# A change to a kernel

A Trainium2 kernel in raw Bass. Each change is traced through the code before it is run; then its result is given, and at the end why.

## The inputs

From the reference program:

~~~python
D_MODEL = 1024
BATCH = 1
SEQ = 256
DEPTH = 1
N_MEM = 256
EPS = 1e-6
NEG = -1e30
A_HEADS = 16
A_HEAD_DIM = 64
A_WIDTH = A_HEADS * A_HEAD_DIM
MOBA_BLOCK = 256
MOBA_TOPK = 3
MOBA_Q_CHUNK = 32
ROPE_THETA = 10000.0
B_HEADS = 8
B_KEY_DIM = 128
B_VAL_DIM = D_MODEL // B_HEADS
B_KEY_WIDTH = B_HEADS * B_KEY_DIM
B_VAL_WIDTH = B_HEADS * B_VAL_DIM
HGRN_CHUNK = 64
X_HEADS = 4
X_HEAD_DIM = D_MODEL // X_HEADS
FFN_HIDDEN = ((8 * D_MODEL + 3 * 256 - 1) // (3 * 256)) * 256
IN_WIDTHS = (A_WIDTH, A_WIDTH, A_WIDTH, B_KEY_WIDTH, B_KEY_WIDTH, B_VAL_WIDTH, B_VAL_WIDTH, D_MODEL, D_MODEL)
IN_WIDTH = A_WIDTH * 3 + B_KEY_WIDTH * 2 + B_VAL_WIDTH * 2 + D_MODEL * 2
DEPTH_2 = 2
CTX_LEN = 256
GRID_W = 64
N_MIXERS = 2
N_LAYERS_A = (DEPTH_2 + 1) // 2
N_LAYERS_B = DEPTH_2 // 2
BRANCH_WIDTH = D_MODEL
DA_HEAD_DIM = 64
DA_HEADS = BRANCH_WIDTH // (2 * DA_HEAD_DIM)
DA_QK_WIDTH = DA_HEADS * 2 * DA_HEAD_DIM
DA_IN_WIDTH = 2 * DA_QK_WIDTH + 2 * BRANCH_WIDTH
def setup_inputs(seed=0):
    out = dict(first_inputs(seed))
    for name, value in second_inputs(seed + 1).items():
        if name != "x":
            out[name + "_2"] = value
    return out
def setup_inputs(seed=0):
    import zlib
    import numpy as np
    out = dict(_drawn_inputs(seed))
    spreads = {}
    factors = {'norm_mix_g': 5.298,
     'hgrn_lb_logits': 2.695,
     'hgrn_norm_g': 7.691,
     'norm_x_g': 8.0,
     'norm_mem_g': 8.0,
     'norm_ffn_g': 3.948,
     'final_norm_g': 2.808,
     'ada_b_2': 2.678,
     'post_g_2': 2.721,
     'a_subln_g_2': 3.35,
     'b_qk_g_2': 8.0}
    for name, (base, spread) in spreads.items():
        noise = np.random.default_rng([zlib.crc32(name.encode()), seed]).standard_normal(out[name].shape)
        drawn = base * np.exp(spread * noise) if base else spread * noise
        out[name] = __import__('jax').numpy.asarray(drawn.astype(out[name].dtype))
    for name, factor in factors.items():
        out[name] = (out[name] * factor).astype(out[name].dtype)
    return out
~~~

## The kernel

This version passes the check below. Parts that the changes do not touch are left out, as marked.

~~~python
import math
from contextlib import ExitStack
import numpy as np
import concourse.bass as bass
from concourse import mybir
F32 = mybir.dt.float32
F32R = mybir.dt.float32r
I32 = mybir.dt.int32
U32 = mybir.dt.uint32
ALU = mybir.AluOpType
ACT = mybir.ActivationFunctionType
AX_X = mybir.AxisListType.X
P = 128
T = 256
D = 1024
DT = D // P
# ... lines 17 to 43 left out
RAW, HL, LOOK = 7, 4, 3
NLIN = 3
def program(nc, dram, out_dram):
    ctx = ExitStack()
    with ctx:
# ... lines 49 to 58 left out
        w_hi = place("w_hi", [P, HL, DT * P], F32R)
        w_lo = place("w_lo", [P, HL, DT * P], F32R)
# ... lines 61 to 88 left out
        Q, K = slab("Q", 3, [DT, T]), slab("K", 4, [DT, T])
# ... lines 90 to 107 left out
        X2, XC = slab("X2", 0, [DT, T]), slab("XC", 1, [DT, T])
        WH, WL = slab("WH", 12, [2, DT, T], F32R), slab("WL", 3, [2, DT, T], F32R)
# ... lines 110 to 112 left out
        Q2, K2 = slab("Q2", 10, [DT, 2 * T]), slab("K2", 8, [DT, 2 * T])
        V2 = slab("V2", 6, [4, D])
# ... lines 115 to 125 left out
        lin = [psum(f"lin{i}") for i in range(NLIN)]
# ... lines 127 to 133 left out
        w_hi_ready, w_lo_ready = sem("w_hi_ready"), sem("w_lo_ready")
# ... lines 135 to 137 left out
        lin_out = [sem(f"lin_out{i}") for i in range(NLIN)]
# ... lines 139 to 149 left out
        op_hi, op_ready = sem("op_hi"), sem("op_ready")
        u_ready = sem("u_ready")
        res_ready = sem("res_ready")
        half_done = sem("half_done")
# ... lines 154 to 171 left out
        steps = []
        tiles = []
        n_lin = [0]
        n_split = [0]
        n_z = [0]
        rot_uses = []
        stage_last = {}
        lin_of = {}
        pending = []
        defer = [False]
# ... lines 182 to 188 stand in the diff
                while k < kts and part != 1:
                    n = min(DT, kts - k)
                    tile = {"stage": stage, "t": tt, "k": k, "n": n, "kind": kind, "i": len(tiles)}
                    tile["s"] = n_split[0]
                    n_split[0] += 1
                    tiles.append(tile)
                    pieces.append(tile)
                    k += n
            g = n_lin[0]
            n_lin[0] += 1
            stage_last[stage] = g
            slot = len(rot_uses)
            if evac[0] == "silu":
                rot_uses.append(("lin", g + 1))
                n_gate[0] += 1
            elif evac[0] == "zgate":
                n_z[0] += 1
                rot_uses.append(("z", n_z[0]))
            if part == 0:
# ... lines 208 to 214 stand in the diff
                s["sq"] = new_sq(evac[3], 0, None, width // P, 1)
                lin_sq[0] = s["sq"]
            s["later"] = defer[0]
            steps.append(("lin", s))
            lin_of[stage, t] = g
            if defer[0]:
                pending.append(s)
        def together(stage, ts):
            members = [s for kind, s in steps if kind == "lin" and (s["stage"], s["t"]) in [(stage, t) for t in ts]]
            members = members[-len(ts):]
            for s in members:
                s["members"] = members
        def operand(H, L, wide=False, ops=None):
            return {"H": H, "L": L, "wide": wide, "ops": ops}
        def new_norm(n_in, W, bank=None):
            n = n_norm[0]
            n_norm[0] += 1
            return {"n": n, "inv": 1.0 / n_in, "w": W, "bank": bank or sum_bank, "own": bank is not None}
        def new_sq(N, k, src, tts, K):
# ... lines 234 to 237 left out
            return {"N": N, "k": k, "src": src, "tts": tts, "K": K, "m": m}
# ... lines 239 to 244 left out
        def own_sums():
            while own_late:
                steps.append(("sqmm", own_late.pop(0)))
        def sq_step(N, k, src, K=DT, after=None, kind="sq"):
            s = new_sq(N, k, src, N["w"] // P, K)
            s["after"] = after
            s["pos"] = n_split[0]
            if kind == "sq":
                steps.append(("sq", s))
                return
            if k:
                steps.append(("sqmm", N["late"]))
            N["late"] = s
            steps.append(("sqa", s))
        def rt_step(N):
            if "late" in N:
                steps.append(("sqmm", N["late"]))
            steps.append(("rt", {"N": N, "n": N["n"], "tts": N["w"] // P}))
        def bc_step(N):
            N["r"] = n_bc[0]
            n_bc[0] += 1
            steps.append(("bc", {"N": N, "n": N["n"], "r": N["r"], "tts": N["w"] // P, "w": N["w"]}))
        def bc_with(N):
            lin_s = steps[-1][1]
            bc_step(N)
            lin_s["bc"] = steps.pop()[1]
        def gain_step(k, src, gain, H, L, after=None, pos=None):
            n_op[0] += 1
# ... lines 273 to 275 left out
        def shift_step(N, layer, st, src, H, L, pos=None):
            first = n_op[0]
            n_op[0] += DT
            n_hi[0] += DT
            for k in range(0, DT, 2):
                steps.append(("shift", {"N": N, "layer": layer, "st": st, "src": src, "H": H, "L": L, "op0": first,
                                        "hi0": n_hi[0] - DT, "u0": n_u[0], "pos": n_split[0] if pos is None else pos,
                                        "k0": k}))
            n_u[0] += DT
# ... lines 285 to 291 left out
        n_norm, n_sq, n_bc, n_op, n_hi, n_u, n_res, n_gate, n_half = ([0] for _ in range(9))
# ... lines 293 to 311 left out
                    tile = {"stage": "ada", "t": n, "k": 0, "n": DT, "kind": "ada", "i": len(tiles), "a": n}
# ... lines 313 to 317 left out
        def ada_turn(g):
            steps.append(("adaturn", {"g": g}))
# ... lines 320 to 362 left out
        ops = []
# ... lines 364 to 369 left out
        def feat8(stage, op, evac, width=T, kts=DT, fill=None):
# ... lines 371 to 426 left out
        def fill_w():
            gate_pieces()
            for _ in range(3):
                if todo:
                    n, t, ev, feat = todo.pop(0)
# ... lines 432 to 443 left out
        ops = []
# ... lines 445 to 470 left out
        for i in range(2 * ROUNDS):
# ... lines 472 to 480 left out
            if kv:
                n, t, ev, feat = kv.pop(0)
# ... lines 483 to 500 left out
        ops = []
        for pr, N in enumerate(hg_norms):
# ... lines 503 to 516 left out
        def residual(stage, op, kts, gain, H, L, beside=None, ada_each=0):
            N = new_norm(D, T)
            ops = []
# ... lines 520 to 540 left out
        def q_x():
            lin_step("q_x", q_todo.pop(0), DT, True, op3, T, ("R", QX, N3))
# ... lines 543 to 545 left out
        def head_x(h):
# ... lines 547 to 554 left out
            return {"units": [u], "blocks": [(0, 0), (128, 256), (256, 128), (384, 384)], "out": (0, 128), "pv": pv,
                    "copies": [(slice(0, 512), probsT, slice(0, 512))], "first": True, "last": True,
                    "evac": ("split", [(CH[:, 2 * h + dv, :], CL[:, 2 * h + dv, :], slice(dv * 256, dv * 256 + 256))
# ... lines 558 to 563 left out
        N4, op4 = residual("wo_x", operand(CH, CL), DT, "norm_ffn", NH, NL)
        steps.append(("silu_c", {}))
        NP = [new_norm(D, T), new_norm(D, T)]
        for t in range(FT):
            if 2 <= t < 2 + 2 * DT:
                ada_some(1)
            if t == 2 + DT + 1:
                ada_turn(0)
            elif t == 2 + 2 * DT + 1:
                ada_turn(1)
            def gate():
                lin_step("gate", t, DT, True, op4, T, ("silu", None, N4))
            def up():
                lin_step("up", t, DT, True, op4, T, ("up", None, N4))
# ... lines 578 to 582 left out
            if 4 <= t < 4 + DT:
                sq_step(NP[1], t - 4, XC[:, t - 4, :], DT, "ctx", "late")
            elif t == 4 + DT:
                rt_step(NP[1])
        ops_c = []
        ffn_done = n_split[0]
        ctx_pieces = []
        def ctx_norm(t):
            if t == 0:
                bc_step(NP[1])
                at = len(steps)
                shift_step(NP[1], 0, 1, XC, WH, WL, ffn_done)
                ops_c.extend(n_op[0] - DT + k + 1 for k in range(DT))
                ctx_pieces.extend(steps[at:])
                del steps[at:]
            elif ctx_pieces:
# ... lines 599 to 616 stand in the diff
            lin_step(stage, t, DT, True, W2, 2 * T, ("act", dst))
# ... lines 618 to 628 stand in the diff
        assert ada_at[0] == DT * ADA_GROUPS
        combo_da, unit_da = len(combos), len(units)
        def head_da(h):
            made = []
            vh = [V2[:, i, h * 128:h * 128 + 128] for i in range(4)]
            for part in range(3):
                us = []
                for s in range(2):
                    qq = Q2[64 * s:64 * s + 64, h, :]
                    kk_ = K2[64 * s:64 * s + 64, h, :]
                    if part < 2:
                        segs = [(0, 512, None)]
                        mm = [(0, 512, qq[:, part * 128:part * 128 + 128], kk_, True, True)]
# ... lines 642 to 646 left out
                if part < 2:
                    blocks = [(kt * 128, kt * 128) for kt in range(4)]
                    copies = [(slice(0, 512), wideT[h % 2][:, :, part * 128:part * 128 + 128], None)]
# ... lines 650 to 653 left out
                if part == 2:
# ... lines 655 to 657 left out
                made.append({"units": us, "blocks": blocks, "out": (0, 128), "pv": pv, "copies": copies, "head": h,
                             "first": True, "last": True, "evac": ("copy", Q2[:, h, :], 512), "need_v": h // 2 * 2})
# ... lines 660 to 663 left out
        def sub_norm(h):
            N = new_norm(P, 512)
            sub.append(N)
            sq_step(N, 0, Q2[:, h, :], 1, ("heads", heads_before + h + 1), "late")
        def sub_apply(h):
            bc_step(sub[h])
            n_res[0] += 1
            steps.append(("headn", {"N": sub[h], "dst": Q2[:, h, :], "gain": ("subln", 0), "res_n": n_res[0],
                                    "heads": heads_before + h + 1}))
        z_early = []
        def gate_early(t):
            z_early.append(t)
            lin_step("z_2", t, DT, True, W2, 2 * T, ("act", K2))
        def fill_da():
            h, part = divmod(fills[0], 3)
            fills[0] += 1
            if part == 1 and h >= 1:
                sub_norm(h - 1)
            elif part == 2 and h >= 1:
                rt_step(sub[h - 1])
            nxt = h + 1
            if part == 0 and nxt < DA_HEADS:
                rope_2(Q2, nxt)
# ... lines 687 to 701 left out
        def gate_half(st, t):
            half = slice(st * T, (st + 1) * T)
# ... lines 704 to 720 left out
        def out_half(st, t):
            half = slice(st * T, (st + 1) * T)
# ... lines 723 to 727 left out
        def add_y(st, k):
            res = XC if st else X2
# ... lines 730 to 762 left out
        for t, N in enumerate(q_norms):
# ... lines 764 to 794 left out
        for part in range(2):
# ... lines 796 to 821 left out
        def fill_gq():
            t, part = divmod(fills_3[0], 2)
# ... lines 824 to 847 left out
        splits = [t for t in tiles if t["kind"] == "split"]
        assert n_norm[0] <= 40
        done_groups = seen_rt = seen_bc = seen_c = 0
        for kind, s in steps:
# ... lines 852 to 866 left out
        def after_lin(eng, g):
            for b in range(NLIN):
                uses = len(range(b, g + 1, NLIN))
                if uses:
                    eng.wait_ge(lin_out[b], uses)
        def lin_done(eng, s):
            if s["part"] == 0:
                eng.wait_ge(half_done, s["half"])
            else:
                eng.wait_ge(w_used, s["pos"])
        def source_ready(eng, after, first):
# ... lines 878 to 889 left out
            elif after[0] == "heads":
                eng.wait_ge(heads_out, after[1])
        def half_views(i):
            grp, r = divmod(i, ROUNDS)
            half = 1 << (r - 1)
            cutv = lambda a: a.rearrange("p h (b c) -> p (h b) c", c=2 * half)
            hs = slice(4 * grp, 4 * grp + 4)
            return half, cutv(decF[:, :, :]), cutv(decB[:, :, :]), cutv(qb[:, hs, :]), cutv(kh[:, hs, :]), \
# ... lines 898 to 902 left out
        def rot_free(eng, slot):
            if slot >= 2:
                kind, n = rot_uses[slot - 2]
                if kind == "rope":
                    eng.wait_ge(roped, n)
                elif kind == "z":
                    eng.wait_ge(gate_used, n)
                else:
                    eng.wait_ge(lin_out[n % NLIN], n // NLIN + 1)
        block = ctx.enter_context(nc.Block())
        @block.sync
        def _(sp):
# ... lines 915 to 919 left out
            def load(tile):
                i = tile["i"]
                if i >= RAW:
                    old = tiles[i - RAW]
                    if old["kind"] == "split":
                        sp.wait_ge(w_hi_ready, old["s"] + 1)
                        sp.wait_ge(w_lo_ready, old["s"] + 1)
# ... lines 927 to 929 left out
                sp.dma_start(raw[:, i % RAW, 0:n], dram[tile["stage"]][tile["t"], :, tile["k"] * P:tile["k"] * P + n])\
# ... lines 931 to 933 left out
            for k in range(0, DT, 2):
                sp.wait_ge(res_ready, last_res - DT + k + 2)
                sp.dma_start(out_dram[:, k:k + 2, :], X2[:, k:k + 2, :]).then_inc(stored, 16)
            sp.wait_ge(stored, 16 * DT // 2)
        @block.tensor
        def _(pe):
            seen_op = []
            def setup(s):
                pe.wait_ge(tables, 2)
                pe.wait_ge(ms_ready, 1)
                nc.tensor.matmul(sum_bank[:, 0:2], ones[0:64, :], lamt[0:64, 0:2], start=True, stop=True)\
                    .then_inc(tables_pe, 1)
            begun = []
            def linear(s):
# ... lines 948 to 960 stand in the diff
                if g >= NLIN:
                    pe.wait_ge(lin_out[g % NLIN], g // NLIN)
                if s["stage"] in ("br_attn", "wo_x"):
                    pe.wait_ge(heads_out, s["groups"])
                if s["stage"] == "w_out":
                    after_lin(pe, stage_last["br_hgrn"])
                if s["stage"] == "ffn_out":
                    after_lin(pe, stage_last["up"])
                op, W = s["op"], s["w"]
                H, L, wide = op["H"], op["L"], op["wide"]
                new = op["ops"] is not None and op not in seen_op
                if new:
                    seen_op.append(op)
                two_streams = len(H.shape) == 4
                def moving(X, k):
                    return (X[:, :, k, :] if wide else X[:, 0, k, :]) if two_streams else X[:, k, :]
                def tokens(X, k, tt):
                    if two_streams:
                        return X[:, tt // 2, k, tt % 2 * P:(tt % 2 + 1) * P]
                    return X[:, k, tt * P:(tt + 1) * P]
                for tile in s["pieces"]:
                    pe.wait_ge(w_hi_ready, tile["s"] + 1)
                    pe.wait_ge(w_lo_ready, tile["s"] + 1)
                    slot = tile["s"] % HL
                    if not s["feat"]:
                        continue
                    for k in range(tile["n"]) if ks is None else ks:
                        wh = w_hi[:, slot, k * P:(k + 1) * P]
                        wl = w_lo[:, slot, k * P:(k + 1) * P]
                        kk = tile["k"] + k
                        first, final = kk == 0, kk == s["kts"] - 1
                        if new:
                            pe.wait_ge(op_ready, op["ops"][kk])
                        if "gates" in s:
                            pe.wait_ge(gate_used, s["gates"] + kk + 1)
                        nc.tensor.matmul(bank[:, 0:W], wh, moving(H, kk), start=first, stop=False)
                        nc.tensor.matmul(bank[:, 0:W], wh, moving(L, kk), start=False, stop=False)
                        last = nc.tensor.matmul(bank[:, 0:W], wl, moving(H, kk), start=False, stop=final)
                    if ks is None or ks[-1] == DT - 1:
                        last.then_inc(w_used, 1)
                if s["feat"]:
                    return
                slot = s["first_slot"]
# ... lines 1004 to 1010 stand in the diff
                    o = bank[:, tt % 2 * 2 * P:(tt % 2 + 1) * 2 * P]
                    for k in range(DT):
                        wh = w_hi[:, slot:slot + 2, k * P:(k + 1) * P]
                        wl = w_lo[:, slot:slot + 2, k * P:(k + 1) * P]
                        xh, xl = tokens(H, k, tt), tokens(L, k, tt)
                        nc.tensor.matmul(o, xh, wh, start=(k == 0), stop=False)
                        nc.tensor.matmul(o, xh, wl, start=False, stop=False)
                        last = nc.tensor.matmul(o, xl, wh, start=False, stop=(k == DT - 1))
                if s["part"] == 0:
                    last.then_inc(half_done, 1)
                else:
                    last.then_inc(w_used, 2)
            def side_by_side(members):
# ... lines 1024 to 1033 stand in the diff
                def moving(X, k):
                    if len(X.shape) == 4:
                        return X[:, :, k, :] if wide else X[:, 0, k, :]
                    return X[:, k, :]
                for k in range(DT):
                    if op["ops"] is not None:
                        pe.wait_ge(op_ready, op["ops"][k])
                    if "gates" in first:
                        pe.wait_ge(gate_used, first["gates"] + k + 1)
                    for s in members:
                        slot = s["pieces"][0]["s"] % HL
                        bank = lin[s["g"] % NLIN]
                        wh = w_hi[:, slot, k * P:(k + 1) * P]
                        wl = w_lo[:, slot, k * P:(k + 1) * P]
                        nc.tensor.matmul(bank[:, 0:W], wh, moving(H, k), start=k == 0, stop=False)
                        nc.tensor.matmul(bank[:, 0:W], wh, moving(L, k), start=False, stop=False)
                        last = nc.tensor.matmul(bank[:, 0:W], wl, moving(H, k), start=False, stop=k == DT - 1)
                        if k == DT - 1:
                            last.then_inc(w_used, 1)
            def adamm(s):
# ... lines 1054 to 1056 left out
                for half, tile in enumerate(s["pair"]):
                    landed(pe, tile)
                for half, tile in enumerate(s["pair"]):
                    for b in range(2):
                        r0 = 32 * (2 * half + b)
                        last = nc.tensor.matmul(ada_bank[s["g"]][r0:r0 + 32, :], silu_c[:, s["k"], :],
                                                raw[:, tile["i"] % RAW, b * 512:(b + 1) * 512],
                                                start=s["k"] == 0, stop=s["k"] == DT - 1)
                    last.then_inc(ada_used, 1)
            def adaturn(s):
# ... lines 1067 to 1069 left out
                for i in range(4):
                    last = nc.tensor.transpose(o_bank[:, i * P:(i + 1) * P], adaT[:, i * P:(i + 1) * P], ident[:, :])
                last.then_inc(ada_turned, 1)
            def sq(s):
                own, bank = s["N"]["own"], s["N"]["bank"]
                pe.wait_ge(sq2_ready if own else sq_ready, s["m"] + 1)
                c0 = s["N"].get("col", 0)
# ... lines 1077 to 1086 left out
                for tt in range(s["tts"]):
                    src = sqr2[:, s["m"] % 4, tt * P:(tt + 1) * P] if own else sqr[:, s["m"] % 2, tt * P:(tt + 1) * P]
                    last = nc.tensor.matmul(bank[:, c0 + 2 * tt:c0 + 2 * tt + 2], src, ones[:, 0:2], start=(s["k"] == 0 and tt == 0),
                                            stop=(s["k"] == s["K"] - 1 and tt == s["tts"] - 1))
                last.then_inc(sq2_used if own else sq_used, 1)
            def bc(s):
# ... lines 1093 to 1098 left out
                for tt in range(s["tts"]):
                    last = nc.tensor.matmul(s["N"]["bank"][:, tt * P:(tt + 1) * P],
                                            rt[:, s["n"], tt:tt + 1].broadcast_to([P, P]), ident[:, :],
                                            start=True, stop=True)
                last.then_inc(bc_ready, 1)
            def score(u):
# ... lines 1105 to 1121 left out
                for c0, w, q_, k_, st, sp_ in u["mm"]:
                    last = nc.tensor.matmul(u["bank"][:, c0:c0 + w], q_, k_, start=st, stop=sp_)
                last.then_inc(scored, 1)
            def transp(cb):
# ... lines 1126 to 1130 left out
                for c0, d0 in cb["blocks"]:
                    last = nc.tensor.transpose(pt_bank[:, d0:d0 + P], src[:, c0:c0 + P], ident[:, :])
                last.then_inc(transposed, 1)
            def values(cb):
                pe.wait_ge(pt_ready, cb["c"] + 1)
                if "need_v" in cb:
                    after_lin(pe, lin_of["v_2", cb["need_v"]])
                if cb["first"] and cb["g0"]:
                    pe.wait_ge(heads_out, cb["g0"])
                r0, m = cb["out"]
                for c0, w, v_, b, st, sp_ in cb["pv"]:
                    moving = probsT[:, cb["c"] % 2, b[0]:b[0] + b[1]] if isinstance(b, tuple) else b
                    last = nc.tensor.matmul(o_bank[r0:r0 + m, c0:c0 + w], v_, moving, start=st, stop=sp_)
                last.then_inc(pv_done, 1)
            def hform(s):
# ... lines 1146 to 1156 left out
                for h in range(4):
# ... lines 1158 to 1162 left out
                    if r <= LEVELS:
                        for tt in range(2):
                            last = nc.tensor.matmul(b[:, o + tt * P:o + (tt + 1) * P], kv_[:, tt * P:(tt + 1) * P],
                                                    qv[:, tt * P:(tt + 1) * P], start=True, stop=True)
                    else:
                        last = nc.tensor.matmul(b[:, o:o + P], kv_[:, 0:P], qv[:, P:2 * P], start=True, stop=True)
                last.then_inc(hg_scored, 1)
            def hvalues(s):
                grp = s["grp"]
                after_lin(pe, stage_last["g_b"])
                pe.wait_ge(hg_taken, (grp + 1) * (LEVELS + 2))
                for h in range(4):
                    hh = 4 * grp + h
                    b = sc_bank[h // 2]
                    o = (h % 2) * 256
                    v_ = [ib[:, i, hh * P:(hh + 1) * P] for i in range(2)]
                    nc.tensor.matmul(b[:, o:o + P], v_[0], probs[:, h // 2, o:o + P], start=True, stop=True)
                    nc.tensor.matmul(b[:, o + P:o + 2 * P], v_[0], probs[:, 2, h * P:(h + 1) * P], start=True, stop=False)
                    last = nc.tensor.matmul(b[:, o + P:o + 2 * P], v_[1], probs[:, h // 2, o + P:o + 2 * P],
# ... lines 1182 to 1188 stand in the diff
                    do[kind](s)
        @block.gpsimd
        def _(pool):
            nc.gpsimd.memset(mhalf[:, :], -0.5).then_inc(pool_const, 1)
            pool.wait_ge(pool_const, 1)
            for kind, s in steps:
                if kind == "rt":
                    pool.wait_ge(ms_ready, s["i"] + 1)
                    n, w = s["n"], s["tts"]
                    if "many" in s:
# ... lines 1199 to 1205 left out
                if kind == "rope" and s["r"] < roped_a:
                    after_lin(pool, s["after_g"])
                    rot_free(pool, s["slot"])
                    for p0 in range(0, P, 2 * s["half"]):
                        h0, h1 = p0 + s["half"], p0 + 2 * s["half"]
                        ins = nc.gpsimd.tensor_copy(rot[h0:h1, s["slot"] % 2, 0:T], s["dst"][p0:h0, :])
                    ins.then_inc(rot_half, 1)
                if kind == "load_mem":
                    pool.wait_ge(sq_ready, DT)
                    pool.wait_ge(op_ready, DT)
# ... lines 1216 to 1237 left out
                if kind == "hform" and s["r"] >= 2:
# ... lines 1239 to 1241 left out
                    half, _f, Bv, _q, kv_, _qd, kd = half_views(i)
                    w = 2 * half if i < 4 else half
                    nc.gpsimd.tensor_tensor(kd[:, :, 0:w], kv_[:, :, 0:w], Bv[:, :, 0:w], ALU.mult).then_inc(hg_k, 1)
        @block.scalar
        def _(act):
# ... lines 1247 to 1253 left out
            def split(upto, stream):
                for i in range(split_done[0], min(upto, len(splits))):
                    tile = splits[i]
                    if tile["i"] >= stream + RAW - 3:
                        return
                    landed(act, tile)
                    if i >= HL:
                        act.wait_ge(w_used, i - HL + 1)
                    n = tile["n"] * P
                    scal.copy(w_hi[:, i % HL, 0:n], raw[:, tile["i"] % RAW, 0:n]).then_inc(w_hi_ready, 1)
                    split_done[0] = i + 1
            def setup(s):
# ... lines 1266 to 1279 left out
            def silu(s):
                if s["evac"][0] == "silu":
                    after_lin(act, s["g"])
                    r = rot[:, s["slot"] % 2, 0:s["w"]]
                    scal.activation(r, r, ACT.Silu).then_inc(silu_done, 1)
            def square(s, src, W):
                m = s["m"]
                if s["N"]["own"]:
                    if m >= 4:
                        act.wait_ge(sq2_used, m - 3)
                    scal.activation(sqr2[:, m % 4, 0:W], src, ACT.Square).then_inc(sq2_ready, 1)
# ... lines 1291 to 1293 left out
                dst = sqr[:, m % 2, 0:W]
# ... lines 1295 to 1297 left out
            def sq(s):
                source_ready(act, s["after"], s["k"] == 0)
                square(s, s["src"], s["N"]["w"])
            def linear(s):
                g, ev, t, W = s["g"], s["evac"], s["t"], s["w"]
                bank = lin[g % NLIN]
                free = lin_out[g % NLIN]
                if ev[0] == "act":
                    lin_done(act, s)
                    scal.copy(ev[1][:, t, 0:W], bank[:, 0:W]).then_inc(free, 1)
                elif ev[0] == "tok":
# ... lines 1309 to 1315 stand in the diff
                        act.wait_ge(rt_ready, ev[3]["rti"] + 1)
                        for tt in range(2) if s["part"] is None else [s["part"]]:
                            ins = scal.activation(ev[1][:, tt, cs], bank[:, tt * 2 * P:(tt + 1) * 2 * P], ACT.Copy,
                                                  scale=rt[:, n, tt:tt + 1])
                        ins.then_inc(free, 1)
                elif ev[0] == "silu" and not s["later"]:
                    silu(s)
                elif ev[0] == "zgate":
                    lin_done(act, s)
                    rot_free(act, s["slot"])
                    scal.activation(rot[:, s["slot"] % 2, 0:W], bank[:, 0:W], ACT.Silu).then_inc(free, 1)
                elif ev[0] == "qk3":
                    lin_done(act, s)
                    square(s["sq"], bank[:, 0:W], W)
                    scal.activation(ev[1][:, t, 0:W], bank[:, 0:W], ACT.Copy, scale=col(*ev[2])).then_inc(free, 1)
            def zgate(s):
                after_lin(act, s["g"])
                rot_free(act, s["slot"])
                if "heads" in s:
                    scal.activation(rot[:, s["slot"] % 2, 0:s["w"]], s["raw"][:, s["t"], :], ACT.Tanh, scale=0.5).then_inc(silu_2, 1)
                else:
                    scal.activation(rot[:, s["slot"] % 2, 0:s["w"]], s["raw"][:, s["t"], :], ACT.Silu).then_inc(silu_2, 1)
# ... lines 1338 to 1343 left out
            def gain(s):
                act.wait_ge(cols_in, 16)
                source_ready(act, "mem" if s["gain"] == "norm_mem" else s["after"], s["k"] == 0)
                if s["pos"]:
                    act.wait_ge(w_used, s["pos"])
                scal.activation(s["H"], s["src"], ACT.Copy, scale=col(s["gain"], s["k"])).then_inc(op_hi, 1)
            def shift(s):
                if s["pos"]:
                    act.wait_ge(w_used, s["pos"])
                for k in range(s["k0"], s["k0"] + 2):
                    act.wait_ge(u_ready, s["u0"] + k + 1)
                    scal.activation(s["H"][:, s["st"], k, :], probs[:, k % 2, 0:T], ACT.Identity,
                                    bias=ada[:, 24 * s["layer"] + k, s["st"]:s["st"] + 1]).then_inc(op_hi, 1)
            def rope(s):
                if s["after_g"] is not None:
# ... lines 1359 to 1361 left out
                r, hf = s["slot"], s["half"]
# ... lines 1363 to 1368 left out
            def score(u):
# ... lines 1370 to 1373 left out
                for j, (c0, w, mask) in enumerate(u["segs"]):
                    dst = probs[:, i % 4, c0:c0 + w]
                    ins = scal.activation(dst, dst if mask is not None else u["bank"][:, c0:c0 + w], ACT.Exp,
                                          bias=stat[:, 0, i % 4, j:j + 1],
                                          scale=u["scale"] if u["rt"] is None else stat[:, 3, i % 4, 0:1],
                                          accum_out=stat[:, 1, i % 4, j:j + 1])
                ins.then_inc(exped, 1)
            def transp(cb):
# ... lines 1382 to 1384 left out
                for src, dst, cs in cb["copies"]:
                    src = pt_bank[:, src]
                    if cs is not None:
# ... lines 1388 to 1394 left out
                    a = 4 * s["grp"] + 2 * j
                    scal.copy(qb[:, a:a + 2, :], sc_bank[j][:, :].rearrange("p (h t) -> p h t", h=2))\
                        .then_inc(hg_out, 1)
            do = {"setup": setup, "lin": linear, "sq": sq, "sqa": sq, "gain": gain, "shift": shift, "score_exp": score,
                  "transp": transp, "rope": rope, "gates": gates_, "hvalues": hvalues,
                  "silu_c": silu_c_, "adaout": adaout, "zgate": zgate, "evac": silu}
            pos = stream = 0
            for kind, s in steps:
                if kind == "lin":
                    for tile in s["pieces"]:
                        split(pos + LOOK, tile["i"])
# ... lines 1406 to 1412 stand in the diff
                        stream = s["stream"]
                if kind in do:
                    do[kind](s)
        @block.vector
        def _(dve):
            chained = [0]
            split_done = [0]
            vec = nc.vector
            def chain(ins):
                chained[0] += 1
                ins.then_inc(dve_chain, 1)
                dve.wait_ge(dve_chain, chained[0])
            def split(upto, stream):
                for i in range(split_done[0], min(upto, len(splits))):
                    tile = splits[i]
                    if tile["i"] >= stream + RAW - 3:
                        return
                    landed(dve, tile)
                    dve.wait_ge(w_hi_ready, i + 1)
                    if i >= HL:
                        dve.wait_ge(w_used, i - HL + 1)
                    n = tile["n"] * P
                    vec.tensor_sub(w_lo[:, i % HL, 0:n], raw[:, tile["i"] % RAW, 0:n],
                                   w_hi[:, i % HL, 0:n].bitcast(F32)).then_inc(w_lo_ready, 1)
                    split_done[0] = i + 1
            def setup(s):
# ... lines 1439 to 1475 left out
            def linear(s):
                if not s["later"]:
                    evacuate(s)
            def evacuate(s):
                if "bc" in s:
                    bc(s["bc"])
                g, ev, t, W = s["g"], s["evac"], s["t"], s["w"]
                bank = lin[g % NLIN]
# ... lines 1484 to 1487 left out
                if ev[0] == "R":
                    vec.tensor_mul(ev[1][:, t, :], bank[:, 0:W], r_of(ev[2], W)).then_inc(free, 1)
                elif ev[0] == "silu":
                    rot_free(dve, s["slot"])
                    vec.tensor_mul(rot[:, s["slot"] % 2, 0:W], bank[:, 0:W], r_of(ev[2], W)).then_inc(free, 1)
# ... lines 1493 to 1498 left out
                elif ev[0] == "zgate":
                    O_, H, L = ev[1:]
# ... lines 1501 to 1503 left out
                    two_parts(H[:, t, :], L[:, t, :], r).then_inc(gate_used, 1)
                elif ev[0] == "gate_a":
                    dve.wait_ge(gates_ready, ab_gates)
                    vec.scalar_tensor_tensor(ga[:, t, :], ga[:, t, :], 1.0, bank[:, 0:W], ALU.add, ALU.mult).then_inc(free, 1)
# ... lines 1508 to 1513 left out
                elif ev[0] == "add":
                    dve.wait_ge(x_again, 16)
                    vec.tensor_add(ev[1][:, t, :], ev[1][:, t, :], bank[:, 0:W]).then_inc(free, 1)
            def zgate(s):
# ... lines 1518 to 1525 left out
                two_parts(s["H"][:, t, :], s["L"][:, t, :], r).then_inc(gate_used, 1)
# ... lines 1527 to 1537 left out
            def bc(s):
                N = s["N"]
                dve.wait_ge(bc_ready, s["r"] + 1)
                vec.tensor_copy(rstd[:, s["r"] % 2, 0:s["w"]], N["bank"][:, 0:s["w"]]).then_inc(rstd_ready, 1)
# ... lines 1542 to 1547 left out
            def gain(s):
                dve.wait_ge(op_hi, s["hi"])
                vec.scalar_tensor_tensor(s["L"], s["src"], col(s["gain"], s["k"]), s["H"].bitcast(F32), ALU.mult,
                                         ALU.subtract).then_inc(op_ready, 1)
            def shift(s):
                r = r_of(s["N"], T)
                j0, st = 24 * s["layer"], s["st"]
                if s["pos"]:
                    dve.wait_ge(w_used, s["pos"])
                dve.wait_ge(transposed, s["combos"])
                if s["op0"]:
                    dve.wait_ge(op_ready, s["op0"])
                k0 = s["k0"]
# ... lines 1561 to 1564 left out
                for k in range(k0, k0 + (3 if k0 == DT - 2 else 2)):
                    if k < DT:
                        if k >= 2:
                            dve.wait_ge(op_ready, s["op0"] + k - 1)
                        vec.scalar_tensor_tensor(probs[:, k % 2, 0:T], s["src"][:, k, :], coef[:, 0, k:k + 1], r,
                                                 ALU.mult, ALU.mult).then_inc(u_ready, 1)
                    if k:
                        j = k - 1
                        dve.wait_ge(op_hi, s["hi0"] + k)
                        vec.scalar_tensor_tensor(s["L"][:, st, j, :], probs[:, j % 2, 0:T], ada[:, j0 + j, st:st + 1],
                                                 s["H"][:, st, j, :].bitcast(F32), ALU.add, ALU.subtract)\
                            .then_inc(op_ready, 1)
# ... lines 1577 to 1584 left out
            def post(s):
                k, st = s["k"], s["st"]
                r = r_of(s["N"], T)
                if k == 0:
                    after_lin(dve, s["g"])
                    j0 = 24 * s["layer"]
                    if s["res_n"] > 1:
                        dve.wait_ge(res_ready, s["res_n"] - 1)
# ... lines 1593 to 1597 left out
                vec.tensor_add(s["res"][:, k, :], s["res"][:, k, :], u).then_inc(res_ready, 1)
            def final(s):
# ... lines 1600 to 1602 left out
                vec.scalar_tensor_tensor(X2[:, k, :], hres[:, k, :], col("final", k), r_of(s["N"], T), ALU.mult,
                                         ALU.mult).then_inc(res_ready, 1)
            def headn(s):
# ... lines 1606 to 1614 left out
                dve.wait_ge(res_ready, s["res_n"])
# ... lines 1616 to 1623 left out
            def hgate(s):
# ... lines 1625 to 1629 left out
                two_parts(HH[:, two, :], HLo[:, two, :], qb[:, two, :]).then_inc(op_ready, 1)
# ... lines 1631 to 1640 left out
            def score(u):
# ... lines 1642 to 1706 left out
            def hform(s):
# ... lines 1708 to 1722 left out
                half, Fv, Bv, qv, kv_, qd, _kd = half_views(i)
                lo = 0 if i < 4 or r == 1 else half
                vec.scalar_tensor_tensor(qd[:, :, lo:2 * half], qv[:, :, lo:2 * half], sc, Fv[:, :, lo:2 * half],
# ... lines 1726 to 1728 left out
                nb = 4 * T // (2 * half)
                end1 = Fv[:, :, half - 1:half].broadcast_to([P, nb, half])
                end2 = Fv[:, :, 2 * half - 1:2 * half].broadcast_to([P, nb, half])
# ... lines 1732 to 1735 left out
                chain(vec.tensor_mul(Bv[:, :, 0:half], Bv[:, :, 0:half], end2))
                dve.wait_ge(hg_qk, i + 1)
                vec.tensor_mul(Fv[:, :, half:2 * half], Fv[:, :, half:2 * half], end1).then_inc(hg_dec, 1)
# ... lines 1739 to 1756 left out
                ins.then_inc(hg_taken, 1)
            do = {"setup": setup, "lin": linear, "rt": rt_, "bc": bc, "cosr": cosr, "gain": gain, "shift": shift,
                  "post": post, "final": final, "headn": headn, "hgate": hgate, "hpre": hpre, "score_exp": score, "pscale": prob,
                  "values_out": values, "rope": rope, "hprep": hprep, "fmix": fmix, "hform": hform, "htake": htake, "evac": evacuate,
                  "adaturn": adaput, "zgate": zgate}
            pos = stream = 0
            for kind, s in steps:
                if kind == "lin":
                    for tile in s["pieces"]:
                        split(pos + LOOK, tile["i"])
# ... lines 1767 to 1773 stand in the diff
                        stream = s["stream"]
                if kind in do:
                    do[kind](s)
def tiled(w):
    k, n = w.shape
    return np.ascontiguousarray(w.reshape(k // P, P, n // P, P).transpose(2, 1, 0, 3).reshape(n // P, P, k))
def feature_major(x):
    return np.ascontiguousarray(x.T.reshape(DT, P, -1).transpose(1, 0, 2))
def constants():
    p = np.arange(P)
# ... lines 1784 to 1787 left out
    for r in range(1, LEVELS + 1):
        half = 1 << (r - 1)
        s_, t_ = p[:, None], p[None, :]
        masks[:, r - 1] = (s_ // (2 * half) == t_ // (2 * half)) & (s_ // half % 2 == 0) & (t_ // half % 2 == 1)
    inv = np.power(f32(10000.0), -np.arange(0, A_HD, 2, dtype=f32) / f32(A_HD)).astype(f32)
    tab = np.zeros((P, 4, T), f32)
    tok = np.arange(T)
    for j, hd in ((0, DA_HD), (2, GQ_HD)):
        axis = hd // 2
        fr = np.power(f32(10000.0), -np.arange(0, axis, 2, dtype=f32) / f32(axis)).astype(f32)
        ang = np.concatenate([(tok // 64).astype(f32)[:, None] * fr, (tok % 64).astype(f32)[:, None] * fr], -1)
# ... lines 1799 to 1802 left out
def kernel(**inputs):
# ... lines 1804 to 1811 left out
    for name, v in (("norm_mix", a["norm_mix_g"]), ("hgrn", a["hgrn_norm_g"]), ("norm_x", a["norm_x_g"]),
                    ("norm_mem", a["norm_mem_g"]), ("norm_ffn", a["norm_ffn_g"]), ("final", a["final_norm_g"]),
# ... lines 1814 to 1818 left out
    put("invfreq", const.pop("invfreq").reshape(1, P))
# ... lines 1820 to 1852 left out
~~~

## The check

Each version is built for the chip and then run in the instruction-level simulator with its race detector on. The run must end, and the outputs must be finite and agree with the reference within bounds. A version can fail by a data race, a semaphore race, a deadlock, NaN or inf, wrong values, a read of memory that it has not written, or a refusal by the build. The simulator fills memory that was never written with NaN and refuses most reads of bytes that still belong to an earlier tile.

## Change 1, to the kernel above

~~~diff
--- before.py
+++ after.py
@@ -182,7 +182,7 @@
         def evac_pending():
             while pending:
                 steps.append(("evac", pending.pop(0)))
-        def lin_step(stage, t, kts, feat, op, width, evac, kind="split", part=None):
+        def lin_step(stage, t, kts, feat, op, width, evac, kind="split", part=None, which=None):
             pieces = []
             for tt in ([t] if feat else [t, t + 1]):
                 k = 0
@@ -208,7 +208,7 @@
                 n_half[0] += 1
             pos = n_split[0]
             s = {"g": g, "pieces": pieces, "feat": feat, "op": op, "w": width, "evac": evac, "part": part,
-                 "t": t, "stage": stage, "pos": pos, "kind": kind, "kts": kts, "half": n_half[0],
+                 "which": part if which is None else which, "t": t, "stage": stage, "pos": pos, "kind": kind, "kts": kts, "half": n_half[0],
                  "slot": slot, "z": n_z[0], "gate": n_gate[0], "first_slot": None if feat or kind != "split" else (pos - 2) % HL}
             assert feat or (pos % 2 == 0)
             if evac[0] == "qk3":
@@ -599,18 +599,7 @@
                 steps.append(ctx_pieces.pop(0))
         N5, _ = residual("ffn_out", operand(FH, FL), FT, None, None, None, ctx_norm, ada_each=1)
         steps.append(("ahead", {}))
-        rt_step(N5)
-        ada_turn(2)
-        bc_step(N5)
-        for k in range(DT):
-            n_res[0] += 1
-            steps.append(("final", {"N": N5, "k": k, "res_n": n_res[0]}))
-            sq_step(NP[0], k, X2[:, k, :], DT, ("res", n_res[0]))
-        rt_step(NP[0])
-        bc_step(NP[0])
-        shift_step(NP[0], 0, 0, X2, WH, WL)
-        ops2 = [n_op[0] - DT + k + 1 for k in range(DT)]
-        W2 = operand(WH, WL, True, ops2)
+        W2 = operand(WH, WL, True)
         def rope_2(dst, t):
             rope_step(dst[:, t, 0:T], 32, tab2[:, 0, :], tab2[:, 1, :], lin_of["q_2" if dst is Q2 else "k_2", t])
         def wide_2(stage, t, dst):
@@ -618,11 +607,36 @@
         def values_2(t):
             for part in range(2):
                 lin_step("v_2", t, DT, False, W2, 2 * T, ("tok", V2, t, None), "split", part)
-        wide_2("q_2", 0, Q2)
-        wide_2("k_2", 0, K2)
-        steps[-1][1]["members"] = steps[-2][1]["members"] = [steps[-2][1], steps[-1][1]]
+        def held_back(emit):
+            emit()
+            return steps.pop()
+        def context(lin_s, ks, tts=None):
+            steps.append(("context", {"s": lin_s[1], "ks": ks, "tts": tts, "op": max(ops_c)}))
+        down_done = n_split[0]
+        q0 = held_back(lambda: wide_2("q_2", 0, Q2))
+        k0 = held_back(lambda: wide_2("k_2", 0, K2))
+        v0 = held_back(lambda: lin_step("v_2", 0, DT, False, W2, 2 * T, ("tok", V2, 0, None), "split", 0, 1))
+        rt_step(N5)
+        ada_turn(2)
+        context(q0, range(DT))
+        bc_step(N5)
+        for k in range(DT):
+            n_res[0] += 1
+            steps.append(("final", {"N": N5, "k": k, "res_n": n_res[0]}))
+            context(k0, [k])
+            sq_step(NP[0], k, X2[:, k, :], DT, ("res", n_res[0]))
+        steps.append(("ahead", {"more": 1}))
+        rt_step(NP[0])
+        context(v0, range(DT), [2])
+        bc_step(NP[0])
+        context(v0, range(DT), [3])
+        shift_step(NP[0], 0, 0, X2, WH, WL, down_done)
+        W2["ops"] = [n_op[0] - DT + k + 1 for k in range(DT)]
+        q0[1]["members"] = k0[1]["members"] = [q0[1], k0[1]]
+        q0[1]["context"] = k0[1]["context"] = v0[1]["context"] = True
+        steps += [v0, q0, k0]
         rope_2(Q2, 0)
-        values_2(0)
+        lin_step("v_2", 0, DT, False, W2, 2 * T, ("tok", V2, 0, None), "split", 1, 0)
         rope_2(K2, 0)
         wide_2("q_2", 1, Q2)
         roped_2 = [n_rope[0]]
@@ -948,13 +962,43 @@
                 if "members" in s:
                     if s is s["members"][0]:
                         side_by_side(s["members"])
-                else:
+                elif "context" not in s:
                     products(s, range(DT // 2, DT) if s["g"] in begun else None)
                 if "bc" in s:
                     bc(s["bc"])
             def begin(s):
                 begun.append(s["g"])
                 products(s, range(DT // 2))
+            def context(c):
+                s, H, L = c["s"], c["s"]["op"]["H"], c["s"]["op"]["L"]
+                bank = lin[s["g"] % NLIN]
+                if c["ks"][0] == 0:
+                    pe.wait_ge(lin_out[s["g"] % NLIN], s["g"] // NLIN)
+                    pe.wait_ge(op_ready, c["op"])
+                    for tile in s["pieces"]:
+                        pe.wait_ge(w_hi_ready, tile["s"] + 1)
+                        pe.wait_ge(w_lo_ready, tile["s"] + 1)
+                if s["feat"]:
+                    slot = s["pieces"][0]["s"] % HL
+                    for k in c["ks"]:
+                        wh = w_hi[:, slot, k * P:(k + 1) * P]
+                        wl = w_lo[:, slot, k * P:(k + 1) * P]
+                        nc.tensor.matmul(bank[:, T:2 * T], wh, H[:, 1, k, :], start=k == 0, stop=False)
+                        nc.tensor.matmul(bank[:, T:2 * T], wh, L[:, 1, k, :], start=False, stop=False)
+                        nc.tensor.matmul(bank[:, T:2 * T], wl, H[:, 1, k, :], start=False, stop=k == DT - 1)
+                    return
+                slot = s["first_slot"]
+                for tt in c["tts"]:
+                    o = bank[:, tt % 2 * 2 * P:(tt % 2 + 1) * 2 * P]
+                    for k in c["ks"]:
+                        wh = w_hi[:, slot:slot + 2, k * P:(k + 1) * P]
+                        wl = w_lo[:, slot:slot + 2, k * P:(k + 1) * P]
+                        xh, xl = (X[:, 1, k, tt % 2 * P:(tt % 2 + 1) * P] for X in (H, L))
+                        nc.tensor.matmul(o, xh, wh, start=(k == 0), stop=False)
+                        nc.tensor.matmul(o, xh, wl, start=False, stop=False)
+                        last = nc.tensor.matmul(o, xl, wh, start=False, stop=(k == DT - 1))
+                    if tt == 3:
+                        last.then_inc(half_done, 1)
             def products(s, ks):
                 g = s["g"]
                 bank = lin[g % NLIN]
@@ -1004,7 +1048,7 @@
                 if s["part"] is None:
                     tts = range(2)
                 elif two_streams:
-                    tts = range(2 * s["part"], 2 * s["part"] + 2)
+                    tts = range(2 * s["which"], 2 * s["which"] + 2)
                 else:
                     tts = [s["part"]]
                 for tt in tts:
@@ -1024,10 +1068,12 @@
                 first = members[0]
                 op, W = first["op"], first["w"]
                 H, L, wide = op["H"], op["L"], op["wide"]
+                if "context" in first:
+                    W, wide = T, False
                 if op["ops"] is not None:
                     seen_op.append(op)
                 for s in members:
-                    if s["g"] >= NLIN:
+                    if s["g"] >= NLIN and "context" not in first:
                         pe.wait_ge(lin_out[s["g"] % NLIN], s["g"] // NLIN)
                     pe.wait_ge(w_hi_ready, s["pieces"][0]["s"] + 1)
                     pe.wait_ge(w_lo_ready, s["pieces"][0]["s"] + 1)
@@ -1182,7 +1228,7 @@
                                             start=False, stop=True)
                     if h % 2:
                         last.then_inc(hg_pv, 1)
-            do = {"setup": setup, "lin": linear, "begin": begin, "sq": sq, "sqmm": sq, "bc": bc, "score_mm": score, "transp": transp,
+            do = {"setup": setup, "lin": linear, "begin": begin, "sq": sq, "sqmm": sq, "bc": bc, "score_mm": score, "transp": transp, "context": context,
                   "values": values, "hform": hform, "hvalues": hvalues, "adamm": adamm, "adaturn": adaturn}
             for kind, s in steps:
                 if kind in do:
@@ -1309,7 +1355,7 @@
                     lin_done(act, s)
                     cs = slice(t * P, (t + 2) * P)
                     if ev[3] is None:
-                        a = 0 if s["part"] is None else 2 * s["part"]
+                        a = 0 if s["part"] is None else 2 * s["which"]
                         scal.copy(ev[1][:, a:a + 2, cs], bank[:, :].rearrange("p (t n) -> p t n", t=2)).then_inc(free, 1)
                     else:
                         n = ev[3]["n"]
@@ -1406,7 +1452,7 @@
                         pos += tile["kind"] == "split"
                         stream = tile["i"] + 1
                 elif kind == "ahead":
-                    split(pos + LOOK, stream)
+                    split(pos + LOOK + s.get("more", 0), stream)
                 else:
                     split(pos + LOOK - 1, stream)
                     if kind == "adamm":
@@ -1767,7 +1813,7 @@
                         pos += tile["kind"] == "split"
                         stream = tile["i"] + 1
                 elif kind == "ahead":
-                    split(pos + LOOK, stream)
+                    split(pos + LOOK + s.get("more", 0), stream)
                 else:
                     split(pos + LOOK - 1, stream)
                     if kind == "adamm":
~~~

### Trace

1. The diff, hunk by hunk.
 - `lin_step` gains `which`, stored as `s["which"]`, defaulting to `part`.
 - The final/shift block before `W2` is removed. `W2` starts with `ops` None.
 - q_2 0, k_2 0 and the first half of v_2 0 are created early, popped from `steps`, and re-added as `[v0, q0, k0]` after the shift. "context" steps and an "ahead" with `more` go between. The second half of v_2 0 uses `which` 0.
 - PE `linear` skips `products` for context steps. A new `context` writes the `lin` banks from stream 1 of WH/WL and increments `half_done`.
 - `products` and the ACT "tok" evacuation take `which` in place of `part`.
 - `side_by_side` uses `W, wide = T, False` for context members and drops their `lin_out` wait.
 - The PE `do` table gains "context". "ahead" on ACT and DVE splits `more` further.

2. Numbering. Let S be `n_split` and G be `n_lin` after ffn_out. The popped steps keep creation order: q0 has g=G and tile S; k0 has G+1 and S+1; v0 has G+2 and tiles S+2, S+3. With NLIN = 3 these are three distinct banks. v0 has `pos` S+4 and `first_slot` (S+2)%4. Since `assert feat or (pos % 2 == 0)` makes S even, the slot is 0 or 2, and `slot:slot+2` stays within HL = 4. The second half has no pieces (`part != 1`), so its `pos` is also S+4, with the same `first_slot` and g=G+3. That is q0's bank.

3. Does a value taken from `n_split` shift because tiles are now created early? `shift_step` would have taken S+4 by default, and `act.wait_ge(w_used, S+4)` would have waited on products that need the shift. The call passes `down_done`, which is S. `sq_step` also stores `n_split[0]`, now S+4. ACT `sq` is printed whole and does not read it. `square` and PE `sq` also receive dicts from `new_sq`, which have no `pos`. Their bodies are partly left out; no printed line reads that `pos`.

4. Who writes what context reads? WH/WL[:,1] come from `shift_step(NP[1], 0, 1, XC, WH, WL, ffn_done)`, whose four pieces (k0 = 0,2,4,6) are emitted inside ffn_out. DVE waits `op_hi`, writes L, then increments `op_ready`. PE waits `op_ready` >= `max(ops_c)`, which covers all eight k for both H and L. The later shift writes WH[:,0] and WL[:,0], disjoint bytes, so the overlap with context reads is harmless.

5. Are the weights split in time? After ffn_out `pos` = S. The first "ahead" gives `split(S+3)`: tiles S, S+1, S+2. That serves q0 and k0. v0 also needs S+3, i.e. `w_hi_ready` >= S+4. The second "ahead" gives `split(S+4)`; its slot wait is `w_used` >= S+3-4+1 = S, which ffn_out alone provides.
 The other gate is `tile["i"] >= stream + RAW - 3`. If q0's tile index is B and `stream` is B, S+3 has index B+3 < B+4 and is admitted, just. `stream` right after an ada step comes from `s["stream"]`, whose setting is left out. The later `assert ada_at[0] == DT * ADA_GROUPS` agrees with 16 calls in the gate loop and 8 in ffn_out, so no ada tile should lie between. A smaller `stream` would leave PE stuck, so this stays the narrowest margin.

6. Is there a cycle around that point? PE order: context q0, bc N5, then eight pairs of context k0 [k] and sq k, context v0 [2], bc NP[0], context v0 [3]. ACT reaches the second "ahead" after its eight squares. Those need finals on DVE and earlier PE sq steps, none behind v0. DVE reaches it after the finals, then waits for ACT's `w_hi_ready`. PE's wait for v0 weights therefore ends, bc NP[0] follows, and the shift proceeds on ACT and DVE. The suspected loop is open.

7. Banks. `context` waits `lin_out[g % NLIN]` >= g//NLIN whenever `ks[0]` is 0: once for q0, once for k0 (k=0), twice for v0. g//NLIN is exactly the number of earlier uses of that bank, so dropping the wait in `side_by_side` loses nothing. Context for q0 fills columns 256:512 over k = 0..7, `start` at 0. k0 does the same one k at a time, with only other banks written in between.
 `side_by_side` then writes 0:256 with `start=k == 0`. Does this destroy the context half? The Trainium skill's PSUM page says `first_mm` clears bits over the bank, not data, and the context group is already finished, so the values stay. For v0, tt=2 fills 0:256 and completes before tt=3 starts at 256:512. The same reasoning closes it.

8. Values. The moving operand for q0 is X[:,0,k,:] into 0:T and context used X[:,1,k,:] into T:2T, matching the former `X[:, :, k, :]` order. For v0, `which` = 1 gives a = 2, so V2[:,2:4] receives stream 1 tokens 0:128 and 128:256 (`tt % 2`). The second half has `which` 0: tts 0 and 1, `tokens` picks stream 0, and a = 0. For other v_2 tiles `which` equals `part`, as before; steps with `part` None still take their own branch.

9. Semaphores. v0 never enters `products`; its single `half_done` increment comes at tt == 3, matching `n_half` and `lin_done` for part 0. `w_used`: q0 makes S+1, k0 S+2, the second half adds 2 for S+4. These match each `pos`. The final matmul of `side_by_side` also covers the uncounted context matmuls, because the skill's TensorE page states matmuls complete in program order.
 `lin_of["v_2", 0]` is overwritten by G+3, so readers of V2 wait for both halves.

10. The reordered lin steps on ACT and DVE. v0's pieces: `split(S+3)`, `split(S+4)`, nothing left to do; `pos` = S+2. ACT waits `half_done`, already fed by PE. q0: `split(S+5, B)`, where S+4 has index B+4 >= B+4, so it returns. Evacuation waits `w_used` >= S+1. k0: `split(S+6, B+1)` takes S+4, waiting `w_used` >= S+1; S+5 returns. The next rope step, with `stream` B+2, takes S+5 after `w_used` >= S+2. PE supplies both counts in `side_by_side` without any ACT evacuation. The backward `stream` only delays. The slots of S+2 and S+3 are reused only after S+3 and S+4, which come from the second half's increment of 2.

11. Evacuation and overwriting. The second half writes q0's bank after waiting `lin_out` for G, i.e. after ACT's copy. V2, Q2 and K2 may share slabs with FFN buffers, but each copy waits on a PE matmul after every ffn_out product. ACT has also passed the shift, hence the finals. ACT reads v0's bank while PE writes the banks of q0 and k0, so no bank is shared.

12. Weighing. Counts, banks, columns and slots all close. The riskiest new access is context's read of v0's second weight tile, closed by `split(pos + LOOK + s.get("more", 0), stream)` with S+3 inside both limits; what remains is the value of `stream` there, which if smaller would give a hang. The forecast is that the version passes.

Verdict before the run: it passes the check (chance of passing: 87 in 100).

### Result

The version passed the check. It also gave the right result on a Trainium2 chip.

## Why change 1 passed

A near version deadlocked:

~~~text
DeadlockException: Deadlock detected!
simulate(): machine quiescent with 52 timeline(s) still parked — deadlock:
  core 0 I-10936: parked on SemWait { wait: SyncWait { sync_type: semaphore, id: 134, ant_name: Some("ms_ready"), wait_mode: sem_ge_imm, wait_value: Some(12), wait_reg: None }, receive_overhead_ns: 35 }
  core 0 I-12448: parked on SemWait { wait: SyncWait { sync_type: semaphore, id: 109, ant_name: Some("w_used"), wait_mode: sem_ge_imm, wait_value: Some(200), wait_reg: None }, receive_overhead_ns: 4 }
[cut]
~~~

From that version to this one:

~~~diff
--- before.py
+++ after.py
@@ -613,4 +613,5 @@
         def context(lin_s, ks, tts=None):
             steps.append(("context", {"s": lin_s[1], "ks": ks, "tts": tts, "op": max(ops_c)}))
+        down_done = n_split[0]
         q0 = held_back(lambda: wide_2("q_2", 0, Q2))
         k0 = held_back(lambda: wide_2("k_2", 0, K2))
@@ -630,5 +631,5 @@
         bc_step(NP[0])
         context(v0, range(DT), [3])
-        shift_step(NP[0], 0, 0, X2, WH, WL)
+        shift_step(NP[0], 0, 0, X2, WH, WL, down_done)
         W2["ops"] = [n_op[0] - DT + k + 1 for k in range(DT)]
         q0[1]["members"] = k0[1]["members"] = [q0[1], k0[1]]
~~~

The easiest place to break is the wait count carried by the call `shift_step(NP[0], 0, 0, X2, WH, WL, down_done)`. Its default is `n_split[0] if pos is None else pos`. In the kernel before this change the call stood ahead of `wide_2("q_2", 0, Q2)`, so the default counted only tiles up to ffn_out; call that S. Now q0, k0 and v0 are created first with `held_back`, so the default would be S+4.

Both ACT and DVE `shift` wait for `w_used` to reach `s["pos"]` before they write anything. With S+4 they would wait for q0, k0 and the second half of v_2 0, since the first half adds only to `half_done`. PE issues `w_used` for q0 and k0 in `side_by_side`, after `pe.wait_ge(op_ready, op["ops"][k])`, whose counts only this shift can reach, so neither side can move. `down_done = n_split[0]`, taken before the first `held_back` and passed as `pos`, restores S, which ffn_out supplies alone.

The near version differs only in those two lines and parked on `w_used` with `wait_value: Some(200)`. The two lines change no other wait, so the deadlock comes from this one. That 200 is its S+4 is likely but not counted, as S cannot be formed from the printed lines, and the message names no engine. The wait on `ms_ready` for 12 is likely a later step held behind the cycle. The rule comes from the code: a wait count must not include work that needs what the waiter does after that wait.

The trace in hindsight. The forecast was right. Step 3 decided it: it computed the default S+4, said that wait would be on products that need the shift, and closed it with `down_done`, which is exactly the pair of lines separating the near version. Recounting the split limits of steps 5 and 10, the bank numbers of steps 2 and 7 and the `w_used` totals of step 9 gives the same values. 

Step 5 rested on left-out lines for `stream` after the ada work; the passing run settles that tile S+3 is split in time. Step 3's doubt over left-out lines of `square` and PE `sq`, and step 11's over slabs, also rested partly on unprinted lines, and the run shows no fault there.

To carry over. When steps are created early and emitted later, recompute every wait count that defaults to a builder counter at creation time, and check that the count does not include the moved work if that work needs what the waiter does after that wait.
